# A change to a kernel

A Trainium2 kernel in raw Bass. Each change is traced through the code before it is run; then its result is given, and at the end why.

## The inputs

From the reference program:

~~~python
D_MODEL = 1024
BATCH = 1
SEQ = 1024
DEPTH = 2
DEC_BATCH = 1
DEC_SEQ = 64
PAST_LEN = 512
CHUNK = 64
QBLK = 128
N_A = DEPTH // 2
N_B = DEPTH - N_A
H_A = 8
DK_A = 64
DV_A = 2 * DK_A
QA = H_A * 2 * DK_A
H_B = 16
KV_B = 4
G_B = H_B // KV_B
DH_B = 64
D_FF = 2816
CONV_W = 3
PLE_DIM = 256
N_BUCKETS = 32
MAX_DIST = 128
EPS = 1e-6
NEG = -1e30
kernel_name = "yoco_diffattn_fox_stream_step"
_drawn_inputs = setup_inputs
def setup_inputs(seed: int = 0) -> dict:
    key = jax.random.key(seed)
    ks = jax.random.split(key, 32)
    def nrm(k, shape, scale):
        return jax.random.normal(k, shape, jnp.float32) * scale
    D = D_MODEL
    return {
        'x_prompt': nrm(ks[0], (BATCH, SEQ, D), 1.0),
        'x_sample': nrm(ks[1], (DEC_BATCH, DEC_SEQ, D), 1.0),
        'p_prompt': nrm(ks[2], (DEPTH, BATCH, SEQ, PLE_DIM), 1.0),
        'p_sample': nrm(ks[3], (DEPTH, DEC_BATCH, DEC_SEQ, PLE_DIM), 1.0),
        'cache_a_k': nrm(ks[4], (N_A, DEC_BATCH, H_A, PAST_LEN, 2 * DK_A), 1.0),
        'cache_a_v': nrm(ks[5], (N_A, DEC_BATCH, H_A, PAST_LEN, DV_A), 1.0),
        'cache_b_k': nrm(ks[6], (DEC_BATCH, KV_B, PAST_LEN, DH_B), 1.0),
        'cache_b_v': nrm(ks[7], (DEC_BATCH, KV_B, PAST_LEN, DH_B), 1.0),
        'cache_b_logf': jax.nn.log_sigmoid(nrm(ks[8], (DEC_BATCH, H_B, PAST_LEN), 1.0) + 2.0),
        'state_ffn_conv': nrm(ks[9], (DEPTH, DEC_BATCH, CONV_W - 1, 2 * D_FF), 1.0),
        'attn_norm': 1.0 + nrm(ks[10], (DEPTH, D), 0.01),
        'w_qkv_a': nrm(ks[11], (N_A, D, 3 * QA), D ** -0.5),
        'lambda_qk': nrm(ks[12], (N_A, 4, DK_A), 0.1),
        'subln_a': 1.0 + nrm(ks[13], (N_A, DV_A), 0.01),
        'w_o_a': nrm(ks[14], (N_A, H_A * DV_A, D), (H_A * DV_A) ** -0.5),
        'rel_bias': nrm(ks[15], (N_BUCKETS, H_A), 0.5),
        'kv_norm': 1.0 + nrm(ks[16], (D,), 0.01),
        'w_kvf_b': nrm(ks[17], (D, 2 * KV_B * DH_B + H_B), D ** -0.5),
        'b_f': 2.0 + nrm(ks[18], (H_B,), 0.1),
        'w_q_b': nrm(ks[19], (N_B, D, H_B * DH_B), D ** -0.5),
        'w_o_b': nrm(ks[20], (N_B, H_B * DH_B, D), (H_B * DH_B) ** -0.5),
        'ffn_norm': 1.0 + nrm(ks[21], (DEPTH, D), 0.01),
        'w_ffn_in': nrm(ks[22], (DEPTH, D, 2 * D_FF), D ** -0.5),
        'ffn_conv_w': nrm(ks[23], (DEPTH, CONV_W, 2 * D_FF), CONV_W ** -0.5),
        'ffn_conv_b': nrm(ks[24], (DEPTH, 2 * D_FF), 0.01),
        'w_ffn_out': nrm(ks[25], (DEPTH, D_FF, D), D_FF ** -0.5),
        'ple_norm': 1.0 + nrm(ks[26], (DEPTH, D), 0.01),
        'w_ple_gate': nrm(ks[27], (DEPTH, D, D), D ** -0.5),
        'w_ple_proj': nrm(ks[28], (DEPTH, PLE_DIM, D), PLE_DIM ** -0.5),
        'final_norm': 1.0 + nrm(ks[29], (D,), 0.01),
    }
def setup_inputs(seed=0):
    import zlib
    import numpy as np
    out = dict(_drawn_inputs(seed))
    spreads = {}
    factors = {'cache_b_logf': 28.199,
     'attn_norm': 4.536,
     'subln_a': 7.956,
     'kv_norm': 23.065,
     'ffn_norm': 5.054,
     'ffn_conv_b': 7.19,
     'ple_norm': 64.0,
     'final_norm': 34.438,
     'cache_a_k': 8.0,
     'cache_a_v': 8.0,
     'cache_b_k': 3.498,
     'cache_b_v': 5.118,
     'b_f': 3.295}
    for name, (base, spread) in spreads.items():
        noise = np.random.default_rng([zlib.crc32(name.encode()), seed]).standard_normal(out[name].shape)
        drawn = base * np.exp(spread * noise) if base else spread * noise
        out[name] = __import__('jax').numpy.asarray(drawn.astype(out[name].dtype))
    for name, factor in factors.items():
        out[name] = (out[name] * factor).astype(out[name].dtype)
    return out
~~~

## The kernel

This version passes the check below. Parts that the changes do not touch are left out, as marked.

~~~python
from contextlib import ExitStack
import numpy as np
import concourse.bass as bass
from concourse import mybir
F32 = mybir.dt.float32
F32R = mybir.dt.float32r
ALU = mybir.AluOpType
ACT = mybir.ActivationFunctionType
AX = mybir.AxisListType
P = 128
D = 1024
KT = D // P
# ... lines 13 to 16 left out
NFF = DFF // P
NU = 2 * NFF
# ... lines 19 to 28 left out
CHUNK = 1024
A_CHUNKS, A_JOBS = 8, 16
PAIRS = NFF - 2
F_ADDS = 6
F_CHUNKS, F_JOBS = 4 + 4 * 5 + 2, 8 + 4 * 5 * 5 + 22
U_KEPT = 12 + 3 * PAIRS
# ... lines 35 to 39 left out
def plan():
    at, c, g = {}, 0, 0
# ... lines 42 to 50 left out
        at[name] = (c, g)
# ... lines 52 to 66 left out
ADDS = {"A": 0, "F0": 24, "B": 24 + 24 * F_ADDS, "F1": 48 + 24 * F_ADDS}
GS = {"A": group_starts("A"), "B": group_starts("B")}
NG = {k: v[-1] for k, v in GS.items()}
TILES_A = 72
# ... lines 71 to 74 left out
    kind, s = AT_STEP[t]
# ... lines 76 to 86 left out
    kind, s = TOKENS[t]
# ... lines 88 to 135 left out
def program(nc, x_prompt, x_sample, p_prompt, p_sample, cache_a_k, cache_a_v, cache_b_k, cache_b_v,
# ... lines 137 to 140 left out
    at = plan()
    ctx = ExitStack()
    with ctx:
        base = (nc.sbuf_base + 63) // 64 * 64
        names = [0]
        def place(word, shape, dt=F32):
            names[0] += 1
            return nc.alloc_sbuf_tensor_at(f"t{names[0]}", shape, dt, offset=base + 4 * word).ap()
        X0, H0, W0 = 0, KT * T, 3 * KT * T
        x = place(X0, [P, KT, T])
        h_hi = place(H0, [P, KT, T], F32R)
        h_lo = place(H0 + KT * T, [P, KT, T], F32R)
# ... lines 153 to 155 left out
        C0 = W0 + 6 * CHUNK
        ident = place(C0, [P, P])
        ident_r = place(C0 + 128, [P, P], F32R)
# ... lines 159 to 192 left out
        N0 = S0 + 14944
# ... lines 194 to 218 left out
        p_a = [place(S0 + 10112, [P, 2, 1024]), place(N0, [P, 2, 1024])]
        o_raw = place(N0 + 2048, [P, T])
        o_rest = place(N0 + 2048, [P, T], F32R)
        oa_high = [place(N0 + 2048 + T + 384 * s, [P, 384], F32R) for s in range(2)]
        osq = place(N0 + 3904, [P, P])
        qkv_hi = [place(W0 + 2 * CHUNK * kind, [P, CHUNK], F32R) for kind in range(3)]
        qkv_lo = [place(W0 + 2 * CHUNK * kind + CHUNK, [P, CHUNK], F32R) for kind in range(3)]
# ... lines 226 to 238 left out
        o_top = place(C0 + 1344, [P, 2, P])
        t_hi = [place(S0 + 1536 * i, [P, 4, 384], F32R) for i in range(3)]
        t_lo = [place(S0 + 4608 + 1536 * i, [P, 4, 384], F32R) for i in range(3)]
        t_raw = [place(S0 + 4608 + 1536 * i, [P, 4, 384]) for i in range(3)]
        U0 = S0 + 9216
        ubuf = [place(U0 + 1096 * s, [P, T + 4]) for s in range(2)]
        cg = place(U0 + 2192, [P, T + 2])
# ... lines 246 to 256 stand in the diff
        ff_raw = [place(S0 + 4 * T * b, [P, 4, T]) for b in range(2)]
        def weight_slots(l):
            e = (at[f"F{l}"][0] + 2) % 2
            o = 1 - e
            words = {"A11": W0 + CHUNK * e, "A21": W0 + CHUNK * (2 + e), "S3": W0 + CHUNK * (4 + e), "S1": W0 + CHUNK * o,
                     "S4": W0 + CHUNK * (2 + o), "A12": W0 + CHUNK * (4 + o), "A22": N0, "S2": N0 + CHUNK}
# ... lines 263 to 269 stand in the diff
        gate = place(S0 + 12 * T, [P, 3, 384])
        kvtok = place(S0, [P, 4, 9, P])
        kvraw = [place(S0 + 4608 + T * s, [P, T]) for s in range(2)]
# ... lines 273 to 277 left out
        kk_lo = place(N0, [P, NK], F32R)
        ck_raw = place(N0 + 1600, [P, 4, P])
        lcat = place(N0 + 2 * T, [16, PAST + TS])
        ytok = [place(S0 + 1024 * b, [P, D]) for b in range(9)]
        Y_BANKS = (4, 5, 6, 7, 0, 1, 2)
        assert 4 * max(N0 + 4 * T, S0 + 17152 + 2 * T) + base <= nc.sbuf_usable_end, (
            4 * (N0 + 4 * T) + base, nc.sbuf_usable_end)
        ps = ctx.enter_context(nc.psum_tensor("ps", [P, 8, 512], F32))
        psf = ps[:, :, :].rearrange("p a b -> p (a b)")
        rel_dram = nc.dram_tensor("rel_rows_dram", [P, 8, RELW], F32, kind="Internal")
        oah_dram = nc.dram_tensor("out_a_high_dram", [P, KT, T], F32, kind="Internal").ap()
        oal_dram = nc.dram_tensor("out_a_low_dram", [P, KT, T], F32, kind="Internal").ap()
        kh_dram = nc.dram_tensor("keys_high_dram", [2 * P, NK], F32, kind="Internal").ap()
        kl_dram = nc.dram_tensor("keys_low_dram", [2 * P, NK], F32, kind="Internal").ap()
# ... lines 292 to 299 stand in the diff
            return ctx.enter_context(nc.semaphore(name))
        rows_loaded, consts_loaded = sem("rows_loaded"), sem("consts_loaded")
        rows_turned, rows_kept = sem("rows_turned"), sem("rows_kept")
        rel_made, rel_copied, rel_stored = sem("rel_made"), sem("rel_copied"), sem("rel_stored")
        setup_v, setup_a, setup_g = sem("setup_v"), sem("setup_a"), sem("setup_g")
        ident_loaded, tok_loaded = sem("ident_loaded"), [sem(f"tok_loaded{s}") for s in range(6)]
        x_turned, x_kept = sem("x_turned"), sem("x_kept")
        first_squared, first_added, first_summed = sem("first_squared"), sem("first_added"), sem("first_summed")
        w_loaded = [sem("w_loaded0"), sem("w_loaded1")]
        w_gained, w_high, w_high_act, w_split = sem("w_gained"), sem("w_high"), sem("w_high_act"), sem("w_split")
        gemm_done, chunk_done = sem("gemm_done"), sem("chunk_done")
        sq_done, acc_done, mean_done, rstd_done = sem("sq_done"), sem("acc_done"), sem("mean_done"), sem("rstd_done")
        sq_last = sem("sq_last")
        hn_done, hh_done, hl_done = sem("hn_done"), sem("hh_done"), sem("hl_done")
# ... lines 314 to 331 left out
        u_kept, pad_set, conv_step, sig_done = sem("u_kept"), sem("pad_set"), sem("conv_step"), sem("sig_done")
# ... lines 333 to 350 left out
        c_high, c_low = sem("c_high"), sem("c_low")
        y_turned, y_kept_v, y_kept_a = sem("y_turned"), sem("y_kept_v"), sem("y_kept_a")
# ... lines 353 to 364 stand in the diff
        blk_done, BLK_DONE = again(first_summed, 9)
        part_done, PART_DONE = again(rows_turned, 7)
        p1_kept, P1_KEPT = again(rows_kept, 7)
        sums_made, SUMS_MADE = again(rel_made, 1)
        ff_stored, FF_STORED = again(rows_loaded, 16 * 13)
        fourth_made, FOURTH_MADE = again(qkv_first[1], 16)
# ... lines 371 to 376 left out
        def norm_hn(n, j):
            return ffn_hn[j] if n in (1, 4) else hn[j % 5]
# ... lines 379 to 389 left out
        def _(sp):
# ... lines 391 to 401 left out
            def load_chunk(c, i, per, dst, src):
                if not (isinstance(i, int) and i == 0 and c < 2):
                    sp.wait_ge(w_split, reg(i, per, c - 1))
# ... lines 405 to 507 left out
            def ffn(l):
                c0, g0 = at[f"F{l}"]
# ... lines 510 to 526 left out
                                   w_ffn_out[l].rearrange("(k p) n -> p k n", p=P)[:, 4 * j:4 * j + 4, 256 * h:256 * h + 256])
                    else:
                        rows_chunk(c, 0, 0, w_ffn_out[l], 4 * j, h)
# ... lines 530 to 551 stand in the diff
                for n in range(PAIRS):
                    done = 8 * (PAIRS * l + n)
                    if n < PAIRS - 1:
                        sp.wait_ge(blk_done, BLK_DONE + done + 1)
                        load_block("A11", n + 1)
                        sp.wait_ge(blk_done, BLK_DONE + done + 3)
                        load_block("A21", n + 1)
                        sp.wait_ge(blk_done, BLK_DONE + done + 4)
                        load_block("A22", n + 1)
                        store_tile(n + 1)
                        sp.wait_ge(blk_done, BLK_DONE + done + 7)
                        load_block("A12", n + 1)
                    else:
                        sp.wait_ge(blk_done, BLK_DONE + done + 1)
                        down_chunk(0, 0)
                        sp.wait_ge(blk_done, BLK_DONE + done + 4)
# ... lines 568 to 570 left out
                        sp.wait_ge(blk_done, BLK_DONE + done + 6)
# ... lines 572 to 605 left out
            sp.wait_ge(hl_done, 24 * 4)
# ... lines 607 to 700 left out
        def _(pool):
# ... lines 702 to 718 left out
            def round_up(c, i=0, per=0):
                slot = c % 2
                by_act = sum(f_chunks - 1 for f in (f0, f1) if c > f)
                pool.tensor_tensor(w_hi[slot], w_raw[slot], zero.broadcast_to([P, CHUNK]), ALU.add).then_inc(w_high, 1)
                pool.wait_ge(w_high, reg(i, per, c + 1 - by_act))
            def take_rest(c):
                slot = c % 2
                pool.tensor_tensor(w_lo[slot][:, :], w_raw[slot][:, :], w_hi[slot][:, :].bitcast(F32),
                                   ALU.subtract).then_inc(w_split, 1)
            def weigh(c, gain):
# ... lines 729 to 734 left out
                pool.wait_ge(w_gained, c - at["K"][0] + 1)
# ... lines 736 to 742 left out
            def combine(l, k):
                made = 12 * l + 3 * k
                h11, h12, h22 = t_raw[0][:, k, :], t_raw[2][:, k, :], t_raw[1][:, k, :]
                pool.wait_ge(hl_done, 24 * (1 + 3 * l) + 20)
                pool.tensor_tensor(h11, h12, h11, ALU.subtract).then_inc(comb_made, 1)
                pool.wait_ge(comb_made, COMB_MADE + made + 1)
                pool.tensor_tensor(h12, h22, h12, ALU.subtract).then_inc(comb_made, 1)
                pool.wait_ge(comb_made, COMB_MADE + made + 2)
                pool.tensor_tensor(h22, h22, h11, ALU.subtract).then_inc(comb_made, 1)
            def pair_weights(l, n):
                c0, m = at[f"F{l}"][0], PAIRS * l + n
                S = slots[l]
                def block_rest(name, high):
                    hi, lo, raw = S[name]
                    pool.wait_ge(blk_high, BLK_HIGH + 8 * m + high)
                    pool.tensor_tensor(lo, raw, hi.bitcast(F32), ALU.subtract).then_inc(blk_split, 1)
# ... lines 759 to 764 left out
                pool.tensor_tensor(S["S3"][2], S["A11"][2], S["A21"][2], ALU.subtract).then_inc(s_made, 1)
                pool.wait_ge(s_made, S_MADE + 4 * m + 1)
                block_rest("A11", 1)
                pool.wait_ge(blk_loaded["A22"], BLK_LOADED + 16 * (m + 1))
# ... lines 769 to 775 stand in the diff
                else:
                    pool.wait_ge(w_split, c0 + 4)
# ... lines 778 to 787 left out
                pool.tensor_tensor(S["S4"][2], S["A12"][2], S["S2"][2], ALU.subtract).then_inc(s_made, 1)
# ... lines 789 to 792 left out
            def ffn_weights(l):
                c0 = at[f"F{l}"][0]
# ... lines 795 to 809 left out
            def split_qkv(kind, h):
# ... lines 811 to 813 left out
                pool.tensor_tensor(qkv_lo[kind], raw, qkv_hi[kind].bitcast(F32), ALU.subtract).then_inc(qkv_split, 1)
            def keys_rest(h, s):
# ... lines 816 to 818 left out
                pool.tensor_tensor(k_lo[:, a:a + w], k_raw[:, 0:w], k_hi[:, a:a + w].bitcast(F32), ALU.subtract).then_inc(k_low, 1)
# ... lines 820 to 822 left out
            def split_output_a(h, s):
# ... lines 824 to 835 left out
                pool.tensor_tensor(lo, o_raw[:, a:a + w], hi.bitcast(F32), ALU.subtract).then_inc(oa_split, 1)
# ... lines 837 to 902 left out
            def scale(n):
# ... lines 904 to 948 left out
        def _(pe):
# ... lines 950 to 953 left out
            def column_jobs(c, i, per, before=None, first_h=None, segments=(0, 1, 2), first_k=0):
                slot = c % 2
                if 0 in segments:
                    pe.wait_ge(w_split, reg(i, per, c + 1))
                for s in segments:
                    a, n = SEGS[s]
                    if before is not None:
                        before(s)
                    for k in range(first_k, KT):
                        if first_h is not None:
                            pe.wait_ge(hl_done, first_h + KT * s + k + 1)
                        m = three(ps[:, s, 0:n], w_hi[slot][:, 128 * k:128 * k + 128],
                                  w_lo[slot][:, 128 * k:128 * k + 128], h_hi[:, k, a:a + n], h_lo[:, k, a:a + n],
                                  k == first_k, k == KT - 1)
                    m.then_inc(gemm_done if s < 2 else chunk_done, 1)
# ... lines 969 to 985 left out
            def mean(n, s):
# ... lines 987 to 990 left out
                pe.matmul(ps[:, s, 0:w], mean_w[:, :], sq[1][:, a:a + w], start=False, stop=True,
                          skip_group_check=True).then_inc(mean_done, 1)
# ... lines 993 to 1183 left out
            def scores_b(n, m):
# ... lines 1185 to 1198 left out
                for c0 in range(0, width, 512):
                    c1 = min(c0 + 512, width)
                    out = psf[:, 1024 * m + c0:1024 * m + c1]
                    pe.matmul(out, q_both[:, m, a:b], k_twice[:, first + c0:first + c1], start=True, stop=False,
                              skip_group_check=True)
                    pe.matmul(out, q_pick[:, m, a:b], k_gates[:, first + c0:first + c1], start=False, stop=c1 < width,
                              skip_group_check=True)
                w = 128 if t < 8 else TS
                pe.matmul(psf[:, 1024 * m + width - w:1024 * m + width], ident_r[:, :], causal_r[:, P - w:P], start=False,
                          stop=True, skip_group_check=True).then_inc(s_done, 1)
            def values_b(k):
# ... lines 1210 to 1216 left out
                for b, (_, vi, r) in enumerate(groups[g]):
                    for part in (bT_hi, bT_lo):
                        mm = pe.matmul(ps[:, 6, 0:256], v_both[r:P, vi, :], part[r:P, k % 2, 256 * b:256 * b + 256],
                                       start=g == 0 and b == 0 and part is bT_hi,
                                       stop=g == len(groups) - 1 and b == len(groups[g]) - 1 and part is bT_lo,
                                       skip_group_check=True)
# ... lines 1223 to 1232 left out
            def queries_b(U, first, end):
                c = cb + U
                for e in range(first, end):
                    s, k = divmod(e, KT)
                    a, w = SEGS[s]
                    if e == 0:
                        pe.wait_ge(w_split, c + 1)
                    if k == 0:
                        pe.wait_ge(qkv_kept, 24 + 3 * U + s)
                    mm = three(ps[:, 7, 0:w], w_hi[c % 2][:, 128 * k:128 * k + 128], w_lo[c % 2][:, 128 * k:128 * k + 128],
                               h_hi[:, k, a:a + w], h_lo[:, k, a:a + w], k == 0, k == KT - 1)
                    if k == KT - 1:
                        mm.then_inc(gemm_done if s < 2 else chunk_done, 1)
            attention_a()
            project_a()
            def ffn(l):
                c0 = at[f"F{l}"][0]
                u0, a0 = U_KEPT * l, ADDS[f"F{l}"]
                h_first, h_second = h_hi[:, 0:4, :], h_hi[:, 4:8, :]
                l_first, l_second = h_lo[:, 0:4, :], h_lo[:, 4:8, :]
                S = slots[l]
                def first_up(c):
                    first_h = 24 * (1 if l == 0 else 4)
                    for s, (a, n) in enumerate(SEGS):
                        for q in range(2):
                            if s == 0:
                                pe.wait_ge(w_split, c + q + 1)
                            hi, lo = w_hi[(c + q) % 2], w_lo[(c + q) % 2]
                            for k in range(KT):
                                pe.wait_ge(hl_done, first_h + KT * s + k + 1)
# ... lines 1263 to 1270 stand in the diff
                                  S[name][1][:, 128 * k:128 * k + 128], hi[:, k, :], lo[:, k, :], start and k == 0, k == 3)
                    return m
                def pair(n):
                    m, kept = PAIRS * l + n, u0 + 12 + 3 * (n - 1)
                    pe.wait_ge(blk_split, BLK_SPLIT + 7 * m + 1)
                    pe.wait_ge(u_kept, kept + 2 if n else u0 + 10)
                    product(0, "A11", h_first[:, :, 0:384], l_first[:, :, 0:384], True).then_inc(part_done, 1)
                    if n:
                        pe.wait_ge(u_kept, kept + 3)
                    product(5, "A11", h_first[:, :, 768:T], l_first[:, :, 768:T], True).then_inc(blk_done, 1)
                    pe.wait_ge(blk_split, BLK_SPLIT + 7 * m + 2)
                    if n:
# ... lines 1283 to 1295 stand in the diff
                    pe.wait_ge(blk_split, BLK_SPLIT + 7 * m + 5)
                    product(1, "S2", t_hi[1], t_lo[1], True).then_inc(blk_done, 1)
# ... lines 1298 to 1300 left out
                    product(3, "S1", t_hi[0], t_lo[0], True).then_inc(blk_done, 1)
# ... lines 1302 to 1308 left out
                def down(j):
                    b, tiles, wide = j % 2, 4 if j < 5 else 2, 2 if j < 5 else 4
                    for job in range(24):
# ... lines 1312 to 1315 left out
                        if r == 0:
                            pe.wait_ge(w_split, c + 1)
# ... lines 1318 to 1321 left out
                        else:
# ... lines 1323 to 1327 left out
                            elif J == 4:
                                pe.wait_ge(u_kept, u0 + U_KEPT - 2)
                            elif J == 5:
                                pe.wait_ge(u_kept, u0 + U_KEPT)
# ... lines 1332 to 1339 left out
                        m.then_inc(gemm_done if r < 3 * wide - 1 else chunk_done, 1)
# ... lines 1341 to 1346 left out
                pe.wait_ge(u_kept, U_KEPT * (l + 1))
                for kind in range(2):
                    pe.transpose(ps[0:88, kind, 0:P], tail[:, 88 * kind:88 * kind + 88], ident[:, :]).then_inc(tail_turned, 1)
# ... lines 1350 to 1488 left out
        def _(act):
# ... lines 1490 to 1527 left out
            def output_kept(b):
                act.wait_ge(rstd_done, 3 * 6 + b // 3 + 1)
                act.wait_ge(y_turned, 2 * b + 2)
                act.activation(ytok[b][:, 512:1024], ps[:, Y_BANKS[(2 * b + 1) % 7], :], ACT.Copy,
                               scale=rstd_cols[:, b:b + 1]).then_inc(y_kept_a, 1)
# ... lines 1533 to 1641 left out
            def job_kept(kind, h, s):
# ... lines 1643 to 1654 left out
                else:
                    if i:
                        act.wait_ge(t_done, SLOT_A["V", i - 1] + 1)
                    act.activation(v_raw[:, 0:w], src, ACT.Copy).then_inc(v_rawed, 1)
            def cached_keys_high(h):
                i = SLOT_A["C", h]
                act.wait_ge(t_done, i + 1)
                act.activation(kc_hi, ps[:, 4 + i % 2, 0:PAST], ACT.Copy).then_inc(kc_high, 1)
# ... lines 1663 to 1671 left out
            def high_b(k):
# ... lines 1673 to 1677 left out
                act.activation(bT_hi[:, k % 2, 0:w], ps[:, 4 + k % 2, 0:w], ACT.Copy).then_inc(t_high, 1)
# ... lines 1679 to 1683 left out
            def output_top(n):
# ... lines 1685 to 1688 left out
                act.activation(o_top[r:r + 64, :, :].rearrange("p m q -> p (m q)"), ps[0:64, 6, 0:256], ACT.Copy).then_inc(o_half, 1)
# ... lines 1690 to 1692 left out
            for n in range(TILES_A + 3):
                if 2 <= n < TILES_A + 2:
# ... lines 1695 to 1697 left out
                if n < TILES_A:
# ... lines 1699 to 1702 left out
                if 2 <= n < TILES_A + 2:
                    output_scale(n - 2)
                if n < TILES_A and job_at(n) is not None:
# ... lines 1706 to 1708 left out
            def ffn(l):
                c0, g0 = at[f"F{l}"]
                u0, f0 = NU * l, NFF * l
                S = slots[l]
                def combined_high(k):
                    made = 12 * l + 3 * k
                    for i, t in enumerate((0, 2, 1)):
# ... lines 1716 to 1733 stand in the diff
                    act.activation(S[name][0], S[name][2], ACT.Copy).then_inc(blk_high, 1)
                def loaded_high(name, n):
                    act.wait_ge(blk_loaded[name], BLK_LOADED + 16 * (PAIRS * l + n + 1))
# ... lines 1737 to 1740 left out
                def last_segment(ub, bank):
                    act.activation(ub[:, 2 + 768:2 + 1024], ps[:, bank, 0:256], ACT.Copy)
                    act.activation(ub[:, 1028:1028 + TS], ps[:, bank, 256:320], ACT.Copy).then_inc(u_kept, 1)
                def sigmoid(t, unit):
# ... lines 1745 to 1753 stand in the diff
                    act.wait_ge(ff_loaded[b][k], FF_LOADED + 16 * ((3 if k < 2 or b == 0 else 2) * l + j // 2 + 1))
                    if j == 0:
                        act.wait_ge(blk_done, BLK_DONE + 8 * (PAIRS * (l + 1) - 1) + 4)
                    elif j == 1:
# ... lines 1758 to 1760 left out
                    act.activation(h_hi[:, 4 * b + k, :], ff_raw[b][:, k, :] if j else ff_first[:, k, :], ACT.Copy).then_inc(ff_high, 1)
                def kept(q, s):
                    ub, (a, w) = ubuf[q % 2], SEGS[s]
                    bank = 3 + s if q == 1 else s
                    if s == 0 and q >= 2:
                        act.wait_ge(conv_step, 3 * (u0 + q - 1))
                    elif s == 0 and l:
                        act.wait_ge(conv_step, 3 * u0)
                    if q < 2 and s < 2:
                        act.wait_ge(gemm_done, g0 + 2 * s + q + 1)
                    else:
                        wait_column_job(c0 + q, g0 + 2 * q, 0, 0, 0, s)
                    if s < 2:
                        act.activation(ub[:, 2 + a:2 + a + w], ps[:, bank, 0:w], ACT.Copy).then_inc(u_kept, 1)
                    else:
                        last_segment(ub, bank)
                def first_copied(n):
# ... lines 1778 to 1781 left out
                    act.activation(p1_sum, ps[:, 0, 0:384], ACT.Copy).then_inc(p1_kept, 1)
                def pair(n):
# ... lines 1784 to 1812 left out
                    act.activation(ubuf[0][:, 2:386], ps[:, 0, 0:384], ACT.Copy).then_inc(u_kept, 1)
                    act.wait_ge(blk_done, BLK_DONE + 8 * m + 7)
                    last_segment(ubuf[0], 5)
                kept(0, 0)
# ... lines 1817 to 1830 stand in the diff
                kept(2, 0)
                kept(2, 1)
                kept(2, 2)
                first_tap(u0 + 1, 0, 1)
                combined_high(3)
                loaded_high("A11", 0)
# ... lines 1837 to 1852 stand in the diff
                made_high("S4", 0, 4)
                sigmoid(1, u0 + 3)
# ... lines 1855 to 1858 left out
                first_tap(u0 + NU - 1, NFF - 1, 0)
                sigmoid(NFF - 1, u0 + NU - 1)
# ... lines 1861 to 1865 left out
            def ple(l, n):
                c0, g0 = at[f"P{l}"]
# ... lines 1868 to 1871 left out
                squares(n, add_done, ADDS[f"F{l}"] + 24 * (F_ADDS - 1), 3)
                act.wait_ge(add_done, ADDS[f"F{l}"] + 24 * F_ADDS)
# ... lines 1874 to 1878 left out
                for k in range(2):
                    for s, (a, w) in enumerate(SEGS):
                        act.wait_ge(p_turned, 6 * l + 3 * k + s + 1)
                        act.activation(act_hi[:, k, a:a + w], ps[:, 3 * k + s, 0:w], ACT.Copy).then_inc(p_high, 1)
# ... lines 1883 to 1885 left out
                for j in range(24):
                    half = j // 12
                    if j % 12 < 11:
                        act.wait_ge(gemm_done, g0 + 11 * half + j % 12 + 1)
# ... lines 1890 to 1892 left out
                    act.activation(pj[:, j // 3, a:a + w], ps[:, 4 + j % 4, 0:w], ACT.Copy).then_inc(pj_kept, 1)
                    high_step(n, j)
                def gate_kept(k, s):
                    w = SEGS[s][1]
                    wait_column_job(c0 + 2 + k, g0 + 22 + 2 * k, 0, 0, 0, s)
# ... lines 1898 to 1949 left out
            def store_kv(n):
                act.wait_ge(t_free, KV_TURNS[n] + 3)
                for a in range(2):
# ... lines 1953 to 1955 left out
                    stored = kv_stored if n < 3 else last_stored
# ... lines 1957 to 2040 left out
        def _(dve):
# ... lines 2042 to 2075 left out
            def normalise(n, steps=range(24)):
                st, col = n, NORMS[n]
                def low(j):
# ... lines 2079 to 2124 left out
            def first_normalised(steps):
                def low(j):
# ... lines 2127 to 2194 left out
            def tokens_kept(kind, index):
                i = SLOT_A[kind, index]
                src = ps[:, 4 + i % 2, :]
                if kind == "C":
                    dve.wait_ge(kc_high, index + 1)
                    dve.tensor_tensor(kc_lo, src, kc_hi.bitcast(F32), ALU.subtract).then_inc(kc_low, 1)
                    return
                h, s = divmod(index, 3)
                dst, stored, kept = (ktok, k_stored, ktok_kept) if kind == "K" else (v_a, v_stored, v_kept)
                dve.wait_ge(t_done, i + 1)
                if h:
                    dve.wait_ge(stored[s], stored_a(s, h))
                dve.tensor_copy(dst[:, 3 * s:3 * s + 3, :], src[:, 0:384].rearrange("p (b d) -> p b d", d=P)).then_inc(kept, 1)
            def queries_low_a(h, s):
# ... lines 2209 to 2211 left out
                dve.scalar_tensor_tensor(q_lo[:, a:a + w], ps[:, j if j < 3 else 7, 0:w], 0.125, q_hi[:, a:a + w].bitcast(F32),
                                         ALU.mult, ALU.subtract).then_inc(qkv_kept, 1)
# ... lines 2214 to 2220 left out
            def low_b(k):
# ... lines 2222 to 2224 left out
                dve.tensor_tensor(bT_lo[:, k % 2, 0:w], ps[:, 4 + k % 2, 0:w], bT_hi[:, k % 2, 0:w].bitcast(F32),
                                  ALU.subtract).then_inc(t_free, 1)
# ... lines 2227 to 2249 left out
            for n in range(TILES_A + 3):
                if n >= 3:
                    output_scaled(n - 3)
                if n < TILES_A:
                    biased(n, 0)
# ... lines 2255 to 2261 stand in the diff
                if token_at(n) is not None:
# ... lines 2263 to 2269 stand in the diff
                    queries_low_a(job[1], job[2])
                if n < 3:
                    first_normalised(range(16 + 3 * n, min(19 + 3 * n, 24)))
            def add_columns(c0, g0, n):
                between = squares_between(n, 21)
                for j in range(24):
                    a, w = SEGS[j % 3]
                    wait_column_job(c0 + j // 3, g0 + 2 * (j // 3), 0, 0, 0, j % 3)
# ... lines 2278 to 2283 left out
            def ffn(l):
                c0, g0 = at[f"F{l}"]
                u0, f0 = NU * l, NFF * l
                for s in range(2):
# ... lines 2288 to 2300 stand in the diff
                        dve.tensor_tensor(t_lo[t][:, k, :], t_raw[t][:, k, :], t_hi[t][:, k, :].bitcast(F32),
# ... lines 2302 to 2308 stand in the diff
                    dve.tensor_tensor(h_lo[:, 4 * b + k, :], ff_raw[b][:, k, :] if j else ff_first[:, k, :], h_hi[:, 4 * b + k, :].bitcast(F32),
                                      ALU.subtract).then_inc(ff_low, 1)
                def padded(unit, t, kind, ready, sums=0):
# ... lines 2312 to 2314 left out
                    dve.wait_ge(u_kept, U_KEPT * l + ready)
# ... lines 2316 to 2334 left out
                def gate_tile(t, unit):
                    dve.wait_ge(sig_done, f0 + t + 1)
                    dve.tensor_tensor(cg, cg, sig, ALU.mult).then_inc(gated, 1)
                    dve.wait_ge(gated, f0 + t + 1)
                    dve.wait_ge(conv_step, 3 * unit + 3)
                    dve.tensor_tensor(ffr[:, 0:TP], cg[:, 0:TP], cv[:, 0:TP], ALU.mult)
                    dve.tensor_tensor(ffr[:, TP:T], cg[:, TP + 2:T + 2], cv[:, TP + 2:T + 2],
                                      ALU.mult).then_inc(ff_made, 1)
# ... lines 2343 to 2353 left out
                def last_low(n):
# ... lines 2355 to 2358 left out
                    dve.tensor_tensor(lo, raw, hi.bitcast(F32), ALU.subtract).then_inc(sums_made, 1)
# ... lines 2360 to 2378 left out
                def add_tiles(j, jobs=range(24)):
                    for job in jobs:
                        h, r = divmod(job, 6)
                        c, g = c0 + 4 + 4 * j + h, g0 + 8 + 20 * j + 5 * h
                        if r < 5:
                            dve.wait_ge(gemm_done, g + r + 1)
# ... lines 2385 to 2387 left out
                        xs = x[:, job // 3, a:a + w]
                        dve.tensor_tensor(xs, xs, ps[:, JOB_BANKS[(24 * j + job) % 8], 0:w], ALU.add).then_inc(add_done, 1)
# ... lines 2390 to 2415 stand in the diff
                gate_tile(1, u0 + 3)
                for n in range(PAIRS):
# ... lines 2418 to 2422 left out
                add_rows(c0 + 24, g0 + 108, 0, 0, 0, squares_between(2 + 3 * l, 22), LAST_BANKS)
# ... lines 2424 to 2426 left out
            def ple(l, n):
                c0, g0 = at[f"P{l}"]
                for k in range(2):
                    for s, (a, w) in enumerate(SEGS):
                        dve.wait_ge(p_high, 6 * l + 3 * k + s + 1)
                        dve.tensor_tensor(act_lo[:, k, a:a + w], ps[:, 3 * k + s, 0:w],
                                          act_hi[:, k, a:a + w].bitcast(F32), ALU.subtract).then_inc(p_low, 1)
# ... lines 2434 to 2468 left out
            def keys_low(n):
                dve.wait_ge(kk_high, 3 * n + 2)
                for d, k0, w in ((0, 0, TP), (TP, TP + PAST, TS)):
                    dve.tensor_tensor(kk_lo[:, k0:k0 + w], kvraw[n][:, d:d + w], kk_hi[:, k0:k0 + w].bitcast(F32),
                                      ALU.subtract).then_inc(kk_low, 1)
# ... lines 2474 to 2603 left out
~~~

## The check

Each version is built for the chip and then run in the instruction-level simulator with its race detector on. The run must end, and the outputs must be finite and agree with the reference within bounds. A version can fail by a data race, a semaphore race, a deadlock, NaN or inf, wrong values, a read of memory that it has not written, or a refusal by the build. The simulator fills memory that was never written with NaN and refuses most reads of bytes that still belong to an earlier tile.

## Change 1, to the kernel above

~~~diff
--- before.py
+++ after.py
@@ -246,11 +246,12 @@
         cv = place(U0 + 2192 + 1096, [P, T + 2])
         sig = place(U0 + 2192 + 2192, [P, T + 2])
         ffr = place(U0 + 2192 + 2192, [P, T + 2])
-        t4_words = [(U0 + 3288, U0 + 3672), (U0 + 4384, U0 + 4768), (N0 + 1152, None), (N0 + 1536, None)]
-        t4_raw = [place(low, [P, 384]) for low, high in t4_words]
-        t4_lo = [place(low, [P, 384], F32R) for low, high in t4_words[:2]] + [h_lo[:, k, 384:768] for k in (2, 3)]
-        t4_hi = [place(high, [P, 384], F32R) for low, high in t4_words[:2]] + [h_hi[:, k, 384:768] for k in (2, 3)]
-        ffn_hn = [t_raw[0][:, k, :] for k in range(4)] + t4_raw + [t_raw[2][:, k, :] for k in range(4)]
+        t4_lo = [h_lo[:, k, 384:768] for k in range(4)]
+        t4_hi = [h_hi[:, k, 384:768] for k in range(4)]
+        T4_BANKS = (7, 3, 4, 1)
+        neg_r = place(C0 + 1344, [P, P], F32R)
+        hn_second = [place(word, [P, 384]) for word in (U0 + 3288, U0 + 4384, N0 + 1152, N0 + 1536)]
+        ffn_hn = [t_raw[0][:, k, :] for k in range(4)] + hn_second + [t_raw[2][:, k, :] for k in range(4)]
         ffn_hn += [t_raw[1][:, k, :] for k in range(4)] + [hn_late[j % 3] for j in range(16, 24)]
         p1_sum, u2_sum, u3_sum = [place(N0 + 2048 + 384 * i, [P, 384]) for i in range(3)]
         ff_first = place(H0 + KT * T, [P, 4, T])
@@ -263,7 +264,6 @@
             return {name: (place(word, [P, 512], F32R), place(word + 512, [P, 512], F32R), place(word + 512, [P, 512]))
                     for name, word in words.items()}
         slots = [weight_slots(l) for l in range(2)]
-        t4_sum = [t4_raw[0:3] + [place(W0 + CHUNK * ((at[f"F{l}"][0] + 3) % 2), [P, 384])] for l in range(2)]
         tail_rows = place(S0 + 8 * T, [88, 2, P])
         ptok = place(S0 + 4 * T, [P, 9, PLE])
         pj = place(S0 + 4 * T, [P, KT, T])
@@ -292,8 +292,6 @@
         ch_dram = nc.dram_tensor("gates_high_dram", [16, NK], F32, kind="Internal").ap()
         cl_dram = nc.dram_tensor("gates_low_dram", [16, NK], F32, kind="Internal").ap()
         ff_dram = nc.dram_tensor("ff_dram", [P, NFF, T], F32, kind="Internal").ap()
-        t4h_dram = nc.dram_tensor("t4_high_dram", [P, 2, 384], F32, kind="Internal").ap()
-        t4l_dram = nc.dram_tensor("t4_low_dram", [P, 2, 384], F32, kind="Internal").ap()
         oh_dram = nc.dram_tensor("out_high_dram", [P, KT, T], F32, kind="Internal").ap()
         ol_dram = nc.dram_tensor("out_low_dram", [P, KT, T], F32, kind="Internal").ap()
         def sem(name):
@@ -353,12 +351,11 @@
         y_stored = [sem(f"y_stored{s}") for s in range(4)]
         def again(signal, count):
             return signal, count
-        comb_hn, COMB_HN = again(x_turned, 18)
+        fourth_summed, FOURTH_SUMMED = again(x_turned, 18)
         comb_made, COMB_MADE = again(x_kept, 18)
         comb_high, COMB_HIGH = again(first_squared, 18)
         comb_low, COMB_LOW = again(first_added, 9)
-        comb_stored = [again(consts_loaded, 96), again(rel_copied, 1)]
-        t4_loaded, T4_LOADED = again(ident_loaded, 16)
+        neg_made, NEG_MADE = again(rel_copied, 1)
         s_made, S_MADE = again(kc_high, HA)
         blk_high, BLK_HIGH = again(kc_low, HA)
         blk_split, BLK_SPLIT = again(bias_masked, HA)
@@ -530,22 +527,11 @@
                 for kt in range(2):
                     for half in range(2):
                         columns_chunk(c0 + 2 * kt + half, 0, 0, w_ffn_in[l], P * kt + DFF * half)
-                def store_fourth(k):
-                    sp.wait_ge(comb_low, COMB_LOW + 16 * l + 4 * k + 4)
-                    sp.dma_start(t4h_dram[:, k, :], t4_hi[k].bitcast(F32)).then_inc(comb_stored[k][0], 16)
-                    sp.dma_start(t4l_dram[:, k, :], t4_lo[k].bitcast(F32)).then_inc(comb_stored[k][0], 16)
                 sp.wait_ge(hl_done, 24 * (1 + 3 * l) + 24)
                 load_block("A22", 0)
-                store_fourth(0)
-                store_fourth(1)
                 sp.wait_ge(chunk_done, c0 + 3)
                 load_block("A11", 0)
                 load_block("A21", 0)
-                sp.wait_ge(gemm_done, g0 + 8)
-                for stored, before in comb_stored:
-                    sp.wait_ge(stored, before + 32 * (l + 1))
-                sp.dma_start(h_hi[:, 0:2, 384:768].bitcast(F32), t4h_dram).then_inc(t4_loaded, 16)
-                sp.dma_start(h_lo[:, 0:2, 384:768].bitcast(F32), t4l_dram).then_inc(t4_loaded, 16)
                 sp.wait_ge(chunk_done, c0 + 4)
                 load_block("A12", 0)
                 store_tile(0)
@@ -769,7 +755,7 @@
                 if n:
                     pool.wait_ge(blk_done, BLK_DONE + 8 * (m - 1) + 5)
                 else:
-                    pool.wait_ge(comb_hn, COMB_HN + 4 * (l + 1))
+                    pool.wait_ge(hl_done, 24 * (1 + 3 * l) + 24)
                 pool.tensor_tensor(S["S2"][2], S["A22"][2], S["S3"][2], ALU.subtract).then_inc(s_made, 1)
                 if n:
                     pool.wait_ge(blk_done, BLK_DONE + 8 * (m - 1) + 6)
@@ -1263,8 +1249,20 @@
                                 m = three(ps[:, 3 * q + s, 0:n], hi[:, 128 * k:128 * k + 128], lo[:, 128 * k:128 * k + 128],
                                           h_hi[:, k, a:a + n], h_lo[:, k, a:a + n], k == 0, k == KT - 1)
                             m.then_inc(gemm_done if s < 2 else chunk_done, 1)
-                    for q in (2, 3):
-                        column_jobs(c + q, 0, 0, lambda s, q=q: pe.wait_ge(u_kept, u0 + ((1, 2, 5)[s] if q == 2 else 7 + s)))
+                    column_jobs(c + 2, 0, 0, lambda s: pe.wait_ge(u_kept, u0 + (1, 2, 5)[s]))
+                    column_jobs(c + 3, 0, 0, lambda s: pe.wait_ge(u_kept, u0 + 7 + s), segments=(0, 1))
+                    pe.wait_ge(neg_made, NEG_MADE + l + 1)
+                    sum_fourth(0)
+                    sum_fourth(1)
+                    column_jobs(c + 3, 0, 0, lambda s: pe.wait_ge(u_kept, u0 + 7 + s), segments=(2,))
+                    sum_fourth(2)
+                def sum_fourth(k):
+                    pe.wait_ge(comb_low, COMB_LOW + 16 * l + 3 * k + 3)
+                    out = ps[:, T4_BANKS[k], 0:384]
+                    pe.matmul(out, ident_r, h_hi[:, 4 + k, 0:384], start=True, stop=False, skip_group_check=True)
+                    pe.matmul(out, ident_r, h_lo[:, 4 + k, 0:384], start=False, stop=False, skip_group_check=True)
+                    pe.matmul(out, neg_r, t_hi[1][:, k, :], start=False, stop=False, skip_group_check=True)
+                    pe.matmul(out, neg_r, t_lo[1][:, k, :], start=False, stop=True, skip_group_check=True).then_inc(fourth_summed, 1)
                 def product(bank, name, hi, lo, start):
                     for k in range(4):
                         m = three(ps[:, bank, 0:hi.shape[2]], S[name][0][:, 128 * k:128 * k + 128],
@@ -1283,13 +1281,12 @@
                         pe.wait_ge(sums_made, SUMS_MADE + 6 * (m - 1) + 3)
                     else:
                         pe.wait_ge(u_kept, u0 + 12)
-                        pe.wait_ge(comb_low, COMB_LOW + 16 * l + 14)
+                        sum_fourth(3)
                     product(2, "S3", t_hi[2], t_lo[2], True).then_inc(blk_done, 1)
                     pe.wait_ge(blk_split, BLK_SPLIT + 7 * m + 3)
                     product(6, "A21", h_first[:, :, 768:T], l_first[:, :, 768:T], True).then_inc(blk_done, 1)
                     pe.wait_ge(blk_split, BLK_SPLIT + 7 * m + 4)
                     if n == 0:
-                        pe.wait_ge(t4_loaded, T4_LOADED + 32 * (l + 1))
                         pe.wait_ge(comb_low, COMB_LOW + 16 * (l + 1))
                     product(4, "A22", h_first[:, :, 384:768], l_first[:, :, 384:768], True)
                     product(6, "A22", h_second[:, :, 768:T], l_second[:, :, 768:T], False).then_inc(blk_done, 1)
@@ -1716,18 +1713,13 @@
                         act.wait_ge(comb_made, COMB_MADE + made + i + 1)
                         act.activation(t_hi[t][:, k, :], t_raw[t][:, k, :], ACT.Copy).then_inc(comb_high, 1)
                 def fourth_high(k):
-                    act.wait_ge(comb_hn, COMB_HN + 4 * l + k + 1)
-                    if k >= 2:
-                        act.wait_ge(gemm_done, g0 + 8)
-                    act.activation(t4_hi[k], t4_sum[l][k], ACT.Copy).then_inc(fourth_made, 1)
+                    act.wait_ge(fourth_summed, FOURTH_SUMMED + 4 * l + k + 1)
+                    act.activation(t4_hi[k], ps[:, T4_BANKS[k], 0:384], ACT.Copy).then_inc(fourth_made, 1)
                 def first_tap(unit, t, kind):
                     n = t + NFF * kind
                     act.wait_ge(pad_done, unit + 1)
                     if t:
                         act.wait_ge(ff_made, f0 + t)
-                    elif kind:
-                        stored, before = comb_stored[0]
-                        act.wait_ge(stored, before + 32 * (l + 1))
                     act.activation((cg, cv)[kind], ubuf[kind][:, 2:T + 4], ACT.Identity, scale=conv_c[l][:, n + 88:n + 89],
                                    bias=conv_c[l][:, n + 132:n + 133]).then_inc(conv_step, 1)
                 def block_high(name):
@@ -1745,9 +1737,6 @@
                     act.wait_ge(conv_step, 3 * unit + 3)
                     if t:
                         act.wait_ge(ff_stored, FF_STORED + 16 * (f0 + t))
-                    else:
-                        stored, before = comb_stored[1]
-                        act.wait_ge(stored, before + 32 * (l + 1))
                     act.activation(sig, cg, ACT.Sigmoid).then_inc(sig_done, 1)
                 def tile_high(j, k):
                     b = j % 2
@@ -1817,14 +1806,13 @@
                 kept(0, 1)
                 kept(1, 0)
                 kept(1, 1)
+                act.activation(neg_r, ident, ACT.Copy, scale=-1.0).then_inc(neg_made, 1)
                 weights_high(c0 + 2, 0)
                 combined_high(0)
                 kept(0, 2)
-                fourth_high(0)
                 first_tap(u0, 0, 0)
                 combined_high(1)
                 weights_high(c0 + 3, 0)
-                fourth_high(1)
                 kept(1, 2)
                 combined_high(2)
                 act.preload_act_table_set("sigmoid_and_others")
@@ -1837,16 +1825,17 @@
                 loaded_high("A21", 0)
                 made_high("S3", 0, 1)
                 kept(3, 0)
-                fourth_high(2)
-                fourth_high(3)
+                fourth_high(0)
+                fourth_high(1)
                 kept(3, 1)
                 sigmoid(0, u0 + 1)
                 loaded_high("A22", 0)
                 kept(3, 2)
-                act.wait_ge(comb_low, COMB_LOW + 16 * (l + 1))
+                fourth_high(2)
                 made_high("S2", 0, 2)
                 made_high("S1", 0, 3)
                 first_tap(u0 + 2, 1, 0)
+                fourth_high(3)
                 first_copied(0)
                 loaded_high("A12", 0)
                 first_tap(u0 + 3, 1, 1)
@@ -2255,7 +2244,7 @@
                     biased(n, 1)
                     maximum_a(n, 0)
                     maximum_a(n, 1)
-                    if n % 9 != 5:
+                    if n % 9 not in (3, 4, 5, 6):
                         difference(n)
                 if 2 <= n < TILES_A + 2:
                     output_kept(n - 2)
@@ -2263,7 +2252,7 @@
                     tokens_kept(*token_at(n))
                 if n >= 3:
                     output_turned(n - 3)
-                if n < TILES_A and n % 9 == 5:
+                if n < TILES_A and n % 9 in (3, 4, 5, 6):
                     difference(n)
                 job = job_at(n) if n < TILES_A else None
                 if job is not None and job[0] == "Q":
@@ -2288,13 +2277,9 @@
                     dve.memset(ubuf[s][:, 0:2], 0.0).then_inc(pad_set, 1)
                 dve.wait_ge(pad_set, 2 * (l + 1))
                 n0 = 1 + 3 * l
-                def combined_fourth(k):
-                    dve.wait_ge(comb_made, COMB_MADE + 12 * l + 3 * k + 3)
-                    if k == 3:
-                        dve.wait_ge(w_split, c0 + 4)
-                    dve.tensor_tensor(t4_sum[l][k], t4_raw[k], t_raw[1][:, k, :], ALU.subtract).then_inc(comb_hn, 1)
                 def combined_low(k, steps=(0, 1, 2)):
                     done = 12 * l + 3 * k
+                    dve.wait_ge(comb_made, COMB_MADE + done + 3)
                     for i in steps:
                         t = (0, 2, 1)[i]
                         dve.wait_ge(comb_high, COMB_HIGH + done + i + 1)
@@ -2302,7 +2287,7 @@
                                           ALU.subtract).then_inc(comb_low, 1)
                 def fourth_low(k):
                     dve.wait_ge(fourth_made, FOURTH_MADE + 4 * l + k + 1)
-                    dve.tensor_tensor(t4_lo[k], t4_sum[l][k], t4_hi[k].bitcast(F32), ALU.subtract).then_inc(comb_low, 1)
+                    dve.tensor_tensor(t4_lo[k], ps[:, T4_BANKS[k], 0:384], t4_hi[k].bitcast(F32), ALU.subtract).then_inc(comb_low, 1)
                 def tile_low(j, k):
                     b = j % 2
                     dve.wait_ge(ff_high, f0 + 4 * j + k + 1)
@@ -2390,26 +2375,22 @@
                         if job % 6 == 3 and (j < 4 or job < 12):
                             tile_low(j + 1, h)
                 dve.wait_ge(hl_done, 24 * n0 + 24)
-                combined_fourth(0)
                 combined_low(0, (0, 1))
                 padded(u0, 0, 0, 5)
                 combined_low(0, (2,))
-                fourth_low(0)
                 tapped(u0, 0, 0)
-                combined_fourth(1)
                 combined_low(1)
-                fourth_low(1)
                 padded(u0 + 1, 0, 1, 6)
-                combined_fourth(2)
                 combined_low(2)
                 tapped(u0 + 1, 0, 1)
-                combined_fourth(3)
                 combined_low(3)
+                fourth_low(0)
+                fourth_low(1)
+                gate_tile(0, u0 + 1)
                 fourth_low(2)
-                fourth_low(3)
-                gate_tile(0, u0 + 1)
                 padded(u0 + 2, 1, 0, 9)
                 tapped(u0 + 2, 1, 0)
+                fourth_low(3)
                 padded(u0 + 3, 1, 1, 12)
                 last_low(0)
                 tapped(u0 + 3, 1, 1)
~~~

### Trace

1. The hunks, in order:
 - Layout: `t4_raw` and its U0/N0 copies go. `t4_hi`/`t4_lo` become `h_hi`/`h_lo[:, k, 384:768]` for k = 0..3. `T4_BANKS = (7, 3, 4, 1)`, `neg_r` at C0+1344 (the start of `o_top`), and `hn_second` at the four old raw addresses are added.
 - `t4_sum` and two DRAM tensors are deleted.
 - Semaphores: `fourth_summed` reuses `x_turned` from 18; `neg_made` reuses `rel_copied` from 1; `comb_hn`, `comb_stored` and `t4_loaded` go.
 - SP: the stores and reloads of the fourth sum go.
 - Pool: the S2 wait becomes `hl_done`.
 - PE: `first_up` splits chunk c+3 and adds `sum_fourth`; `pair(0)` calls `sum_fourth(3)` and drops `t4_loaded`.
 - ACT: `fourth_high` reads PSUM and moves later; waits leave `first_tap`, `sigmoid` and the point before S2; `neg_r` is written.
 - DVE: `combined_fourth` goes, `combined_low` gains a wait, `fourth_low` reads PSUM and moves; `difference(n)` is deferred at n % 9 in 3..6.

2. Is the arithmetic kept? Formerly `t4_raw[k] - t_raw[1][:, k, :]`. `ffn_hn[4..7]` is `hn_second`, so normalised tile 4+k, segment 0, has its rounded parts in `h_hi[:, 4 + k, 0:384]` and `h_lo`. The four matmuls add `ident_r` times those two and `neg_r` times `t_hi[1]` and `t_lo[1]`. `neg_r` is `ident` through `ACT.Copy, scale=-1.0`, hence exactly -I. The flags are start on the first and stop on the last. Every operand is F32R, K = M = 128 and N = 384, which fits a bank. The value matches up to the residue of the split.

3. `comb_low` counts. DVE issues `combined_low(0)` to `(3)`, 12 increments, before any `fourth_low`. The third of each k is `t = 1`. For k=0 PE waits 16l+3; for k=2, 16l+9; for k=3, 16l+12: the needed `t_lo[1]` each time. `product(2, "S3", t_hi[2], t_lo[2])` formerly waited 14 and now follows `sum_fourth(3)` at 12, which covers all of t = 2. A22 waits 16(l+1), all four `fourth_low`.

4. Can `combined_low` overwrite `t_raw[0]` before `combine` has finished with it? Pool's third operation is `h22 - h11`, reading `t_raw[0]`, and `t_lo[0]` has the same bytes. The new `dve.wait_ge(comb_made, COMB_MADE + done + 3)` replaces the ordering that `combined_fourth` gave. Closed.

5. `t4_hi[k]` overwrites segment 1 of `h_hi`, which column jobs read. `sum_fourth(0)` is issued after `column_jobs(c + 3, ..., segments=(0, 1))`, and `fourth_high(0)` waits for `fourth_summed`. The Trainium skill's TensorE page states that MATMULs start and complete in program order, so the last segment 1 reader has finished. The separate segment 2 job reads from column 768 on. `t4_lo` follows through `fourth_made`. The A22 product reads the new data after `comb_low` 16(l+1).

6. PSUM banks.
 - ACT's `u_kept` sequence is (0,0)=1, (0,1)=2, (1,0)=3, (1,1)=4, (0,2)=5, (1,2)=6, (2,s)=7..9, (3,s)=10..12.
 - Job (c+3, 1) waits 8, so banks 3 and 4, last holding unit 1's first two segments, have been read.
 - Bank 1 takes `sum_fourth(3)` after `u_kept` 12, past `kept(3,1)`.
 - Bank 7's earlier work in attention and projections feeds x and thus these norms; its evacuation precedes the `hl_done` that PE waited for, as far as the printed lines show.
 - The next writers: bank 4 by `product(4, "A22")` and bank 1 by `product(1, "S2")`, both after `comb_low` 16(l+1); bank 3 by `product(3, "S1")`, later still.
 - ACT's read and DVE's read of one bank are ordered by `fourth_made`. No collision.

7. Pool's S2 raw lies at N0+1536 and its high half at N0+1024, over `hn_second[2]` and `[3]`. Could a norm still be reading them? `hl_done` 24(1+3l)+24 comes after every low part, and each low part needs its high part. ACT writes the high half only after `s_made`. Closed.

8. Removed waits on ACT. `first_tap` with kind 1 writes `cv` at U0+3288, over `hn_second[0]`; `sig` at U0+4384 lies over `hn_second[1]`. `first_tap` waits `pad_done`, made by DVE's `padded`, which follows `dve.wait_ge(hl_done, 24 * n0 + 24)`. `sigmoid` waits `conv_step`, later again. The copies that the DMAs stored from no longer exist, so the `comb_stored` waits guard nothing. The `comb_low` wait before S2 guarded `t4_raw` at N0, also gone.

9. `neg_r` lifetime. ACT writes it after `kept(1, 1)`; PE waits `NEG_MADE + l + 1`, 2 for l=0 and 3 for l=1, with one increment per layer. ACT's later `o_top` writes come after its own `fourth_summed` waits, so PE has finished with `neg_r`. In layer 1 it is made again, after attention B's output has passed through the projection and the norm. Any other tenant of C0+1344 lies in lines left out.

10. Semaphore reuse. `fourth_summed` gets four PE increments per layer, and ACT waits 18+4l+k+1. Both bases were already used in the passing code with the same starting counts. `ident_loaded` and `consts_loaded` are simply not used again by these aliases.

11. Deadlock, following the four queues for n=0.
 - PE at c+3, segment 0 needs `u_kept` 7, reached once ACT passes `combined_high(2)`; these need only Pool's `comb_made`.
 - `sum_fourth(0)` and `(1)` need `comb_low` 3 and 6: DVE's `combined_low(1)` follows `tapped(u0)`, served by `first_tap(u0)`, already earlier on ACT.
 - `sum_fourth(2)` needs `combined_low(2)` after `padded(u0+1)` at `u_kept` 6. Good.
 - ACT: `kept(3,0)`, `fourth_high(0)`, `(1)`, `kept(3,1)`, `sigmoid(0)`, `kept(3,2)`, `fourth_high(2)`. DVE: `fourth_low(0)`, `(1)`, `gate_tile(0)`, `fourth_low(2)`, `padded(u0+2)`. The orders agree.
 - ACT's `first_tap(u0+2)` needs that `padded` and `ff_made`, both supplied. `fourth_high(3)` then needs `sum_fourth(3)`, which waits for A11, the second `blk_split` and `u_kept` 12; S3 and A21 were made earlier on ACT. The S2 and S1 highs before it need Pool, which at n=0 has no `blk_done` wait in the lines printed.
 - DVE's `tapped(u0+2)` needs only that `first_tap`; `fourth_low(3)` follows. No cycle shows.

12. SP without the reloads: A22 after `hl_done`, A11/A21 after `chunk_done` c0+3, A12 after c0+4. These waits are kept.

13. Could the `difference` deferral hang attention A? At n=3, DVE runs `output_kept(1)`, any token copy and `output_turned(0)` before `difference(3)`; those output calls serve older tiles. At n=5 this order already stood. Whether a token transpose at n=3, 4 or 6 waits on PE work that needs `difference(n)` is settled in lines left out. Each n still gets exactly one call, since both tests carry the same tuple and `n < TILES_A`.

14. Weighing: no printed line leads to a fault. The riskiest new access is ACT writing `t4_hi` over `h_hi` segment 1, closed by `fourth_summed` behind the last segment 1 job. What remains open is the `difference` order and the hidden tenants of C0+1344. The forecast is that the version will pass.

Verdict before the run: it passes the check (chance of passing: 81 in 100).

### Result

The version passed the check. It also gave the right result on a Trainium2 chip.

## Why change 1 passed

A near version failed with a data race:

~~~text
RaceCondition: Single-core race (core 0)
WRITE(t112_160) without proper synchronization with prior op READ(t115_163) which is Pool instruction #145, but this WRITE is only synchronized with Pool instructions through #143.
Prior Instruction I-1846 :  PL TensorTensor wait:S[x_kept]>=20 out=[dt.float32@t116_164_set:[[1536, 128], [1, 384]]] in=[dt.float32@t116_164_set:[[1536, 128], [1, 384]], dt.float32@t115_163_set:[[1536, 128], [1, 384]]] op=AluOpType.subtract  update:S[x_kept]++1
[cut]
~~~

From that version to this one:

~~~diff
--- before.py
+++ after.py
@@ -2280,4 +2280,5 @@
                 def combined_low(k, steps=(0, 1, 2)):
                     done = 12 * l + 3 * k
+                    dve.wait_ge(comb_made, COMB_MADE + done + 3)
                     for i in steps:
                         t = (0, 2, 1)[i]
~~~

The place most easily broken is DVE's `combined_low`. It writes `t_lo[0]`, which is placed at the same words as `t_raw[0]`, and Pool's third subtraction in `combine` still reads `t_raw[0]` as `h11`. At step 0, waiting on `comb_high` alone covers only the first subtraction, because ACT raises it after `comb_made` reaches `COMB_MADE + made + 1`.

The old code had `combined_fourth(k)` first, with `dve.wait_ge(comb_made, COMB_MADE + 12 * l + 3 * k + 3)`. The change deletes it and puts the same wait at the head of `combined_low`.

The near version differs only by that line. Its message shows a Pool subtraction that waits `S[x_kept]>=20`, which is 18 + 2, hence the third one for `l = 0`, `k = 0`. Its out and first input share one tensor and its second input is t115, the shape of `h22 - h11`. The write to t112 is ordered only through Pool #143, while the reader is #145: the first and third of the three. The part of the message shown prints no writing instruction. `place` numbers its tensors in order, so with t115 as `t_raw[0]`, t112 is `t_lo[0]`, and in the printed lines only `combined_low` writes that, at step 0.

The rule comes from the message and the code: a write must be ordered after every earlier reader of the same bytes on another engine, not only the first producer. The passing run and the chip run both succeeded.

The trace in hindsight. The forecast was right. Step 4 decided it: it asked whether `combined_low` can overwrite `t_raw[0]` early and closed it on the new wait, the exact line the near version lacks.

Recounting agrees: `comb_low` 3, 6, 9, 12; `u_kept` 12 after `kept(3, 2)`; `neg_made` 2 and 3.

Step 6 rested on left-out lines for bank 7, step 9 for other tenants of C0+1344, and step 13 for the deferred `difference`. The pass settles these doubts for the simulator's checks, and the chip run gave the right result.

To carry over. When a change deletes an operation that also waited for a later count, check whether the operations that follow relied on that wait before they overwrite bytes shared under another name, and count which reader the remaining waits reach.
